# A change to a kernel

A Trainium2 kernel in raw Bass. Each change is traced through the code before it is run; then its result is given, and at the end why.

## The inputs

From the reference program:

~~~python
D_MODEL = 2048
BATCH = 1
SEQ = 256
DEPTH = 2
DEC_BATCH = 8
DEC_SEQ = 1
PAST_LEN = 2048
PAGE_SIZE = 128
N_A_LAYERS = DEPTH // 2
N_B_LAYERS = DEPTH - N_A_LAYERS
RMS_EPS = 1e-6
D_POOL = D_MODEL
POOL_WINDOWS = (2, 4, 8, 16)
N_POOL_GROUPS = len(POOL_WINDOWS)
POOL_GROUP_DIM = D_POOL // N_POOL_GROUPS
POOL_STATE = max(POOL_WINDOWS) - 1
HEAD_DIM = 128
DIL_PATTERNS = ((128, 1), (512, 4), (2048, 16))
N_DIL_GROUPS = len(DIL_PATTERNS)
HEADS_PER_GROUP = D_MODEL // 256
N_KV_HEADS = HEADS_PER_GROUP // 2
KV_DIM = N_KV_HEADS * HEAD_DIM
DIL_BLOCK = 128
MAX_WINDOW = max(w for w, _ in DIL_PATTERNS)
N_MEM = 256
MEM_HEADS = 4
MEM_HEAD_DIM = 128
MEM_DIM = MEM_HEADS * MEM_HEAD_DIM
D_FF = -(-8 * D_MODEL // (3 * 256)) * 256
kernel_name = 'yoco_pool_dilated_mem_decoder_step'
~~~

The reference program's inputs, by name, type and shape:

~~~text
x_prompt: float32 [1, 256, 2048]
x_sample: float32 [8, 1, 2048]
mem_prompt: float32 [1, 256, 2048]
state_pool: float32 [1, 8, 15, 2048]
cache_win_k: float32 [8, 2048, 4, 128]
cache_win_v: float32 [8, 2048, 4, 128]
cache_mem_k: float32 [2, 8, 256, 4, 128]
cache_mem_v: float32 [2, 8, 256, 4, 128]
norm_mix: float32 [2, 2048]
norm_mem_q: float32 [2, 2048]
norm_mem_kv: float32 [2, 2048]
norm_ffn: float32 [2, 2048]
pool_w_in: float32 [1, 2048, 2048]
pool_w_group: float32 [1, 4, 512, 512]
pool_scale: float32 [1, 2048]
pool_w_out: float32 [1, 2048, 2048]
norm_kv: float32 [2048]
w_k_shared: float32 [2048, 512]
w_v_shared: float32 [2048, 512]
dil_w_q: float32 [1, 2048, 3072]
dil_w_o: float32 [1, 1024, 2048]
mem_w_q: float32 [2, 2048, 512]
mem_w_k: float32 [2, 2048, 512]
mem_w_v: float32 [2, 2048, 512]
mem_w_o: float32 [2, 512, 2048]
ffn_w_gate: float32 [2, 2048, 5632]
ffn_w_up: float32 [2, 2048, 5632]
ffn_w_down: float32 [2, 5632, 2048]
norm_final: float32 [2048]
~~~

## The kernel

This version passes the check below. Parts that the changes do not touch are left out, as marked.

~~~python
from contextlib import ExitStack
import numpy as np
import concourse.bass as bass
from concourse import mybir
F32 = mybir.dt.float32
F32R = mybir.dt.float32r
ALU = mybir.AluOpType
ACT = mybir.ActivationFunctionType
AX = mybir.AxisListType
P = 128
D = 2048
DC = D // P
TP = 256
TS = 8
T = TP + TS
FF = 5632
FC = FF // P
MEMD = 512
NH_MEM = 4
KVH = 4
NG = 3
NH = 8
DILS = (1, 4, 16)
PAST = 2048
WIN_KEYS = 128
NST = 15
# ... lines 27 to 29 left out
BLK = 2048
NSPLIT = 4
# ... lines 32 to 34 left out
PHASES = [
    ("memload", 0, 4),
    ("xload", 0, 1),
# ... lines 38 to 48 stand in the diff
N0, G0 = {}, {}
_n = _g = 0
for _name, _nb, _ni in PHASES:
    N0[_name], G0[_name] = _n, _g
# ... lines 53 to 55 left out
TURN0, _t = {}, 0
for _name, _nb, _ni in PHASES:
    if _nb == 0:
        TURN0[_name] = _t
# ... lines 60 to 72 stand in the diff
H0 = {"p": 0, "z": 8, "m0": 16, "f0": 21, "dil": 43, "m1": 52, "f1": 57}
GEN = {"memkv0": 0, "mix0": 1, "memq0": 2, "ffn0": 3, "kv": 4, "mix1": 5, "memq1": 6, "ffn1": 7}
# ... lines 75 to 80 stand in the diff
def trunk(nc, a, o):
    (y_p, y_s, pool_p, pool_s, wk_p, wv_p, k_s, v_s, mem_k_p, mem_v_p) = o
    ctx = ExitStack()
    with ctx:
        def sb(name, shape, dt=F32):
# ... lines 86 to 94 stand in the diff
        xs_flat = sb("xs_flat", [P, DC * 2 * T])
        with nc.sbuf_tensor("hA", [P, 8, 2, T], F32R) as hA:
            pass
        hA_flat = sb("hA_flat", [P, 8 * 2 * T])
        with nc.sbuf_tensor("hB", [P, 8, 2, T], F32R) as hB:
            pass
# ... lines 101 to 108 stand in the diff
        gains = sb("gains", [P, 176])
# ... lines 110 to 113 left out
        small = sb("small", [P, 32])
# ... lines 115 to 122 stand in the diff
        siluF = tmp[:, 2 * T:4 * T].rearrange("p (m t) -> p m t", m=2)
# ... lines 124 to 130 left out
        invc = tmp[:, 2232:2296].rearrange("p (g t) -> p g t", g=4)
# ... lines 132 to 138 stand in the diff
        S = tmp[:, 0:1152]
        Pn = tmp[:, 1152:1536]
        PT = tmp[:, 1536:1920]
        Pm = tmp[:, 0:1024].rearrange("p (a q j) -> p a q j", a=2, q=2)
# ... lines 143 to 149 stand in the diff
        Vrep = tmp[:, 2064:2320].rearrange("p (b d) -> p b d", b=2)
# ... lines 151 to 160 stand in the diff
        acc_free = sem("acc_free")
        high_ready, low_ready = sem("high_ready"), sem("low_ready")
        xs_ready = sem("xs_ready")
        h_ready = sem("h_ready")
        ssq_ready, stat_ready, std_ready = sem("ssq_ready"), sem("stat_ready"), sem("std_ready")
        silu_ready = sem("silu_ready")
        zeros_ready = sem("zeros_ready")
        s_ready, s_free = sem("s_ready"), sem("s_free")
        nb_ready, e_ready, p_ready = sem("nb_ready"), sem("e_ready"), sem("p_ready")
# ... lines 170 to 177 stand in the diff
        y_stored = sem("y_stored")
        stored = [sem("stored0"), sem("stored1")]
        out_done = sem("out_done")
        vs_done = sem("vs_done")
        vrep_in = sem("vrep_in")
        def counter():
            seen = {}
            def following(eng, which):
                seen[which.name] = seen.get(which.name, 0) + 1
                eng.wait_ge(which, seen[which.name])
# ... lines 188 to 192 left out
        def quad_block(w, i, k0=0):
# ... lines 194 to 228 left out
        def raw_as(slot, nk):
            return raw[:, slot, :].rearrange("p (k c) -> p k c", k=nk)
        def cached(key, j=0):
# ... lines 232 to 236 left out
            if key == ("x", 1):
                return (V[:, :, :], mV[:, 1, :, :])[j].rearrange("p c k -> p (c k)")
# ... lines 239 to 245 stand in the diff
        def load_cached(eng, key):
# ... lines 247 to 263 left out
            else:
                src = a["cache_win_k" if kind == "dk" else "cache_win_v"][i].rearrange("t h d -> t (h d)")
                for g, d in enumerate(DILS):
                    rows = src[PAST - WIN_KEYS * d:PAST, :].rearrange("(p q) c -> p q c", q=d)[:, 0, :]
                    eng.dma_start(cached(key, g), rows).then_inc(done, 16)
# ... lines 269 to 275 stand in the diff
            rows, dst = (P, raw[:, c, :]) if c < 2 else (TS, att[0:TS, 0:D])
            g = G0["y"] + k
            banks = ab if c == 1 else acc
            src = banks[0:rows, 2 * (g % 2):2 * (g % 2) + 2, :].rearrange("p b c -> p (b c)")
            return rows, dst[:, 1024 * j:1024 * (j + 1)], src, Rc[0:rows, c:c + 1]
        block = ctx.enter_context(nc.Block())
# ... lines 282 to 300 stand in the diff
            for l in range(2):
# ... lines 302 to 338 left out
        def _(eng):
            at = [0]
# ... lines 341 to 349 stand in the diff
                    at[0] += 1
            def root(k, width=T, cols=0):
                eng.wait_ge(stat_ready, k)
                if width:
                    last = nc.scalar.activation(std[:, 0:width], ab[:, 3, 0:width], ACT.Sqrt, bias=eps[:, :], scale=1.0 / D)
                if cols:
                    last = nc.scalar.activation(stdc[:, 0:2], ab[:, 3, 300:302], ACT.Sqrt, bias=eps[:, :], scale=1.0 / D)
                if cols == 3:
                    last = nc.scalar.activation(stdc[0:TS, 2:3], ab[0:TS, 3, 302:303], ACT.Sqrt, bias=eps[0:TS, :],
                                                scale=1.0 / D)
                last.then_inc(std_ready, 1)
            def softmax_exp(parts):
                following(eng, nb_ready)
                for out, in_, b, d in parts:
                    last = nc.scalar.activation(out, in_, ACT.Exp, bias=small[:, b:b + 1], scale=SCALE,
                                                accum_out=small[:, d:d + 1])
                last.then_inc(e_ready, 1)
# ... lines 367 to 402 stand in the diff
                    n, g, turns = N0[f"f{l}g{part}"], G0[f"f{l}g{part}"], PARTS[part] // 2
# ... lines 404 to 442 left out
            for gi in range(4):
                upto(N0["grp"] + gi + 2)
                for j in range(2):
                    g = G0["grp"] + 2 * gi + j
                    eng.wait_ge(half_used, 2 * (N0["grp"] + gi) + 1 + j)
                    eng.wait_ge(h_ready, 8 + (2 * gi - 1 + j if gi else 0))
                    eng.wait_ge(acc_free, g)
                    for m in range(2):
# ... lines 451 to 458 stand in the diff
            root(STAT["kv"], T, 3)
# ... lines 460 to 466 left out
            for hp in range(4):
                for j in range(6):
                    upto(N0["dq"] + 6 * hp + j + 2)
                    if hp and j in (0, 2):
# ... lines 471 to 486 stand in the diff
            upto(N0["do"] + 2)
# ... lines 488 to 494 left out
            dil_samples_exp(0)
# ... lines 496 to 503 stand in the diff
            nc.scalar.preload_act_table(ACT.Sqrt)
            root(STAT["final"], 0, 3)
            for k in range(1, 6, 2):
                eng.wait_ge(turned, TURN0["y"] + k + 1)
# ... lines 508 to 512 left out
        def _(eng):
# ... lines 514 to 532 left out
            def xs_wait(gen):
                return lambda k: eng.wait_ge(xs_ready, 16 * GEN[gen] + k + 1)
# ... lines 535 to 592 left out
            def turn_item(g, parts):
                item_free(g)
                for rows, j, n, src in parts:
                    last = nc.tensor.transpose(acc[0:rows, 2 * (g % 2) + j // 4, (j % 4) * P:(j % 4) * P + n],
                                               src, ident[0:src.shape[0], 0:src.shape[0]])
                last.then_inc(turned, 1)
            def statistics(k, width=T, cols=0):
                eng.wait_ge(ssq_ready, k)
                for m in range(2 if width else 0):
                    last = mm(ab[:, 3, 0:width], ones[:, :], ssq[:, m, 0:width], start=m == 0, stop=m == 1)
                for c in range(cols):
                    tn = P if c < 2 else TS
                    for m in range(2):
                        last = mm(ab[0:tn, 3, 300 + c:301 + c], ssq[:, m, c * P:c * P + tn], ones[:, 0:1],
# ... lines 607 to 617 stand in the diff
                        last = mm(ab[:, h % 2, q * TP:(q + 1) * TP], qm[:, h, q * P:(q + 1) * P], mKT[:, l, h, :],
                                  start=True, stop=True)
                    last.then_inc(s_ready, 1)
                def turn_probabilities(h):
                    following(eng, p_ready)
                    for k in range(2):
                        for q in range(2):
                            last = nc.tensor.transpose(ab[:, 2, k * TP + q * P:k * TP + (q + 1) * P],
                                                       Pm[:, h % 2, q, k * P:(k + 1) * P], ident[:, :])
# ... lines 627 to 713 stand in the diff
                a_, hh, kv = (h // 2) % 2, h % 2, h // 2
                eng.wait_ge(acc_free, G0["dq"] + 3 * (h // 2) + 3)
# ... lines 716 to 730 left out
            def dil_out(h):
# ... lines 732 to 734 left out
                mm(ab[:, 3, P:TP], V[:, 1, v], PT[:, TP:TP + P], start=False, stop=True).then_inc(o_ready, 1)
            gk = G0["dk"]
            def dil_turn_keys(b):
                cached_landed(eng, ("dk", b))
# ... lines 739 to 773 stand in the diff
            def dil_last():
                dil_scores(6)
                dil_turn_keys(0)
                dil_scores(7)
# ... lines 778 to 809 stand in the diff
# ... lines 810 to 892 left out
            pair_phase("do", 8, 1, htile)
            mem_layer(1)
            for k in range(6):
# ... lines 896 to 910 left out
                last.then_inc(turned, 1)
        @block.vector
        def _(eng):
            v = nc.vector
# ... lines 915 to 925 stand in the diff
                    lo(at[0])
                    at[0] += 1
            def block_used(n, more=0, half=2):
                eng.wait_ge(half_used, more * 2 + (2 * n + half))
# ... lines 930 to 1087 left out
            def maxima(parts):
                for in_, c, ax in parts:
                    v.tensor_reduce(small[:, c + 8:c + 9], in_, ax, ALU.max)
                eng.drain()
                for i, (_, c, _) in enumerate(parts):
                    last = v.tensor_scalar(small[:, c:c + 1], small[:, c + 8:c + 9], -SCALE, None, ALU.mult)
                    if i == len(parts) - 1:
                        last.then_inc(nb_ready, 1)
            def inverses(c, n=2):
# ... lines 1097 to 1108 stand in the diff
                return v.tensor_tensor(dst[1], src, dst[0].bitcast(F32), ALU.subtract)
            def mem_attention(l):
# ... lines 1111 to 1125 left out
                def head_turned():
                    following(eng, t_ready)
# ... lines 1128 to 1150 stand in the diff
                rms(STAT[f"memq{l}"])
                upto(n + 3)
# ... lines 1153 to 1158 stand in the diff
                head_probabilities(1)
                upto(mo + 1)
# ... lines 1161 to 1192 stand in the diff
# ... lines 1193 to 1291 left out
            def dil_turned():
                following(eng, t_ready)
# ... lines 1294 to 1300 stand in the diff
# ... lines 1301 to 1326 left out
            def dil_samples_rows(q):
                eng.wait_ge(v_used, VU0["dil"] + 4 * q + 4)
                v.scalar_tensor_tensor(out=Os[:, q, :], in0=Vrep[:, q, :], scalar=small[:, 8 + q:9 + q],
                                       in1=ab[:, (3, 0)[q], 0:P], op0=ALU.mult, op1=ALU.add).then_inc(os_ready, 1)
# ... lines 1331 to 1341 left out
            eng.drain()
            dil_samples_max(0)
            dil_samples_probabilities(0)
            dil_samples_turned(0)
            dil_samples_max(1)
            dil_samples_probabilities(1)
            dil_samples_turned(1)
            eng.wait_ge(vrep_in, 16 * TS)
            dil_samples_rows(0)
            following(eng, t_ready)
            samples_out(1, NH, 0)
            dil_samples_rows(1)
            following(eng, t_ready)
            samples_out(2, NH, 1).then_inc(h_ready, 1)
            eng.drain()
            for j in range(8):
                n = N0["do"] + j
                upto(n + 2)
# ... lines 1360 to 1369 left out
        def _(eng):
            gp = nc.gpsimd
            def squares(done, width=T):
                for j in range(8):
# ... lines 1374 to 1377 left out
                    if j:
# ... lines 1379 to 1381 left out
                        eng.drain()
            def taken(g):
                eng.wait_ge(acc_free, g + 1)
            def by_item(g):
# ... lines 1386 to 1399 stand in the diff
# ... lines 1400 to 1419 left out
            eng.dma_start(mem_k_p[1, 0].rearrange("(c p) h d -> p c (h d)", p=P),
                          stage2.rearrange("p (c k) -> p c k", c=2)).then_inc(stored[1], 16)
            for j in range(2):
                taken(G0["ut"] + j)
                src, cols = (stage_m, stage_u)[j], slice(1024 * j, 1024 * (j + 1))
# ... lines 1425 to 1430 stand in the diff
            squares(by_item(G0["f0d2"]))
            taken(G0["vsh"] + 1)
            eng.dma_start(v_s.rearrange("b t h d -> (b t) (h d)"), Vsm).then_inc(vs_done, 16)
            eng.dma_start(wv_p[0].rearrange("(c p) h d -> p c (h d)", p=P), V[:, :, :]).then_inc(out_done, 16)
# ... lines 1435 to 1447 left out
            for i, (key, _) in enumerate(later):
                if i >= 5:
                    kind, b = later[i - 5][0]
                    if kind == "dk":
                        eng.wait_ge(turned, TURN0["dk"] + 2 * (b + 1))
# ... lines 1453 to 1458 stand in the diff
            squares(by_item(G0["f1d2"]))
            eng.wait_ge(out_done, 16 * 4)
            eng.wait_ge(stored[0], STORED[4])
            eng.wait_ge(stored[1], STORED[5])
# ... lines 1463 to 1491 left out
~~~

## The check

Each version is built for the chip and then run in the instruction-level simulator with its race detector on. The run must end, and the outputs must be finite and agree with the reference within bounds. A version can fail by a data race, a semaphore race, a deadlock, NaN or inf, wrong values, a read of memory that it has not written, or a refusal by the build. The simulator fills memory that was never written with NaN and refuses most reads of bytes that still belong to an earlier tile. The race detector takes semaphore waits and drains, with what follows from them, as order. Queue order serves between TensorE's matmuls and transposes, except in the row-tile case below; on another engine it does not order a compute instruction's write after an earlier compute instruction's read, whatever the distance. It also counts as data races, when nothing orders them, two engines on one PSUM bank and 32-partition quadrant, reads included; two matmuls from different row tiles of one tiling mode into one bank and quadrant; and two Pool instructions in which different Q7 cores both read or both write the same 16 partitions, the cores being counted from each operand's start partition. A wait on an engine's compute instruction covers its earlier compute instructions. Most reads of SBUF or PSUM bytes last written under another tensor's name are refused, padding included.

## Change 1, to the kernel above

~~~diff
--- before.py
+++ after.py
@@ -38,11 +38,11 @@
     ("memk0", 4, 2), ("memv0", 4, 1), ("memkt0", 0, 1),
     ("memk1", 4, 2), ("xt", 0, 5), ("st", 0, 2), ("memv1", 4, 1), ("memkt1", 0, 1),
     ("win", 16, 8), ("grp", 4, 8), ("ut", 0, 2), ("wout", 16, 8),
-    ("mq0", 4, 2), ("mk0", 0, 8), ("mo0", 4, 8),
+    ("mq0", 4, 2), ("mo0", 4, 8),
     ("f0g0", 32, 16), ("f0d0", 16, 8), ("f0g1", 32, 16), ("f0d1", 16, 8), ("f0g2", 24, 12), ("f0d2", 12, 8),
     ("ksh", 4, 2), ("vsh", 4, 2), ("kt", 0, 2),
     ("dq", 24, 12), ("dk", 0, 16), ("do", 8, 8),
-    ("mq1", 4, 2), ("mk1", 0, 8), ("mo1", 4, 8),
+    ("mq1", 4, 2), ("mo1", 4, 8),
     ("f1g0", 32, 16), ("f1d0", 16, 8), ("f1g1", 32, 16), ("f1d1", 16, 8), ("f1g2", 24, 12), ("f1d2", 12, 8),
     ("y", 0, 6),
 ]
@@ -60,13 +60,13 @@
         _t += _ni
 CACHED = [(("mem", 0), 7), (("mem", 1), 8), (("x", 0), 4), (("x", 1), 1), (("x", 2), 3), (("state", 0), 2)]
 for _l in range(2):
-    CACHED += [((f"mk{_l}", i), s) for i, s in enumerate((5, 0, 1, 2))]
-    CACHED += [((f"mv{_l}", i), s) for i, s in enumerate((3, 5, 0, 1))]
+    CACHED += [((f"mk{_l}", i), s) for i, s in enumerate((9, 10, 5, 9))]
+    CACHED += [((f"mv{_l}", i), s) for i, s in enumerate((0, 1, 2, 9))]
     if _l == 0:
         CACHED += [(("dk", b), (b - 1) % 5 if b else 6) for b in range(TS)]
         CACHED += [(("dv", b), (b + 7) % 5) for b in range(TS)]
 CACHED_SLOT = dict(CACHED)
-CACHED_LAND, _c = {}, [0] * 9
+CACHED_LAND, _c = {}, [0] * 11
 for _k, _s in CACHED:
     _c[_s] += 48 if _k[0][0] == "d" else 32 if _k == ("x", 1) else 16
     CACHED_LAND[_k] = _c[_s]
@@ -75,6 +75,7 @@
 E0 = {"m0": 0, "dil": NH_MEM + 2, "m1": NH_MEM + 2 + NH + 2}
 SC0 = {"m0": 0, "dil": TS, "m1": 2 * TS}
 VU0 = {"m0": 0, "dil": TS, "m1": 2 * TS}
+KT0 = {"m0": 0, "m1": TS}
 STORED = [16, 16, 48, 48, 64, 64]
 GAINS_IN = 16 * 7
 STAT = {"mem": 1, "mix0": 2, "memq0": 3, "ffn0": 4, "kv": 5, "memq1": 6, "ffn1": 7, "final": 8}
@@ -86,9 +87,11 @@
             return ctx.enter_context(nc.sbuf_tensor(name, shape, dt))
         def sem(name):
             return ctx.enter_context(nc.semaphore(name))
-        raw = sb("raw", [P, 2, BLK])
         whi = sb("whi", [P, NSPLIT, BLK], F32R)
-        wlo = sb("wlo", [P, NSPLIT, BLK], F32R)
+        with nc.sbuf_tensor("wlo", [P, NSPLIT, BLK], F32R) as wlo:
+            pass
+        raw = sb("raw", [P, NSPLIT, BLK])
+        kx = sb("kx", [P, 2 * BLK])
         x = sb("x", [P, DC, T])
         with nc.sbuf_tensor("xs", [P, DC, 2, T], F32R) as xs:
             pass
@@ -101,8 +104,9 @@
         att = sb("att", [P, 16 * T])
         mKT = sb("mKT", [P, 2, NH_MEM, TP])
         mV = sb("mV", [P, 2, 2, MEMD])
-        KT = sb("KT", [P, KVH, T])
-        V = sb("V", [P, 2, MEMD])
+        kv_flat = sb("kv_flat", [P, KVH * T + 2 * MEMD])
+        KT = kv_flat[:, 0:KVH * T].rearrange("p (h t) -> p h t", h=KVH)
+        V = kv_flat[:, KVH * T:KVH * T + 2 * MEMD].rearrange("p (c k) -> p c k", c=2)
         mask = sb("mask", [P, NG, 2 * P])
         ident = sb("ident", [P, P])
         ones = sb("ones", [P, P])
@@ -115,8 +119,12 @@
         tmp = sb("tmp", [P, 2360])
         qd = att[:, 0:12 * T].rearrange("p (a g h t) -> p a g h t", a=2, g=NG, h=2)
         qm = att[:, 0:4 * T].rearrange("p (h t) -> p h t", h=NH_MEM)
-        KTb = att[:, 0:2 * 12 * 129].rearrange("p (a k j) -> p a k j", a=2, k=12)
-        KTm = att[:, 4 * T:4 * T + 2048].rearrange("p (a h j) -> p a h j", a=2, h=NH_MEM)
+        def KTb(b):
+            home, at = ((kx, 0), (kx, 1548), (att, 0), (att, 1548))[b % 4]
+            return home[:, at:at + 1548].rearrange("p (k j) -> p k j", k=12)
+        def KTm(b):
+            home, at = ((kx, 0), (att, 4 * T), (kx, BLK), (hA_flat, 8 * T))[b // 2]
+            return home[:, at + (b % 2) * 1024:at + (b % 2 + 1) * 1024].rearrange("p (h j) -> p h j", h=NH_MEM)
         QzD = att[:, 3168:3936].rearrange("p (g b k h) -> p g b k h", g=NG, b=TS, k=KVH)
         QzM = att[:, 3936:4064].rearrange("p (b h c) -> p b h c", b=TS, h=NH_MEM)
         gateF = tmp[:, 0:2 * T].rearrange("p (m t) -> p m t", m=2)
@@ -132,7 +140,7 @@
         stage = att[:, 0:1024]
         stage2 = att[:, 1024:2048]
         stage_m = tmp[:, 0:1024]
-        stage_u = KT[:, :, :].rearrange("p h t -> p (h t)")[:, 0:1024]
+        stage_u = kv_flat[:, 0:1024]
         zF = tmp[:, 0:4 * T].rearrange("p (j m t) -> p j m t", j=2, m=2)
         gain_rows = att[:, 2048:2304]
         Vsm = att[0:TS, 2304:2816]
@@ -143,7 +151,6 @@
         PTm = tmp[:, 1024:1536].rearrange("p (k t) -> p k t", k=2)
         PsD = tmp[:, 0:774].rearrange("p (b g j) -> p b g j", b=2, g=NG)
         PsDf = tmp[:, 0:774].rearrange("p (b j) -> p b j", b=2)
-        PsM = tmp[:, 0:512].rearrange("p (b j) -> p b j", b=2)
         PTzD = tmp[:, 776:1544].rearrange("p (g b k h) -> p g b k h", g=NG, b=TS, k=KVH)
         PTzM = tmp[:, 1808:2064].rearrange("p (k b h c) -> p k b h c", k=2, b=TS, h=NH_MEM)
         Os = tmp[:, 1552:1808].rearrange("p (b d) -> p b d", b=2)
@@ -151,10 +158,11 @@
         std = sb("std", [P, T])
         stdc = sb("stdc", [P, 3])
         sq = sb("sq", [P, 2, T])
+        PsM = sq[:, :, 0:TP]
         acc = ctx.enter_context(nc.psum_tensor("acc", [P, 4, 512], F32))
         ab = ctx.enter_context(nc.psum_tensor("ab", [P, 4, 512], F32))
         ident_in, gains_in, mask_in = sem("ident_in"), sem("gains_in"), sem("mask_in")
-        raw_in = [sem("raw_in0"), sem("raw_in1")]
+        raw_in = [sem(f"raw_in{i}") for i in range(NSPLIT)]
         hi_ready, lo_ready = sem("hi_ready"), sem("lo_ready")
         half_used = sem("half_used")
         turned = sem("turned")
@@ -170,8 +178,10 @@
         t_ready, pt_ready = sem("t_ready"), sem("pt_ready")
         o_ready, os_ready = sem("o_ready"), sem("os_ready")
         scored = sem("scored")
+        kt_ready, kt_free = sem("kt_ready"), sem("kt_free")
+        qz_ready = sem("qz_ready")
         v_used = sem("v_used")
-        cached_in = [sem(f"cached_in{i}") for i in range(9)]
+        cached_in = [sem(f"cached_in{i}") for i in range(11)]
         y_ready = sem("y_ready")
         y_out = [sem("y_out0"), sem("y_out1")]
         rms_ready = sem("rms_ready")
@@ -239,7 +249,8 @@
             if key[0] in ("x", "state"):
                 return xs_flat[:, s * BLK:(s + 1) * BLK]
             if key[0][0] == "m":
-                return hA_flat[:, 8 * T:8 * T + BLK] if s == 5 else xs_flat[:, s * BLK:(s + 1) * BLK]
+                home, at = {5: (hA_flat, 8 * T), 9: (kv_flat, 0), 10: (kx, BLK)}.get(s, (xs_flat, s * BLK))
+                return home[:, at:at + BLK]
             if s == 6:
                 return (mKT[:, 0, 0:2, :], mKT[:, 0, 2:4, :])[j].rearrange("p h t -> p (h t)") if j < 2 else mV[:, 0, 0, :]
             return xs_flat[:, (3 * s + j) * MEMD:(3 * s + j + 1) * MEMD]
@@ -269,7 +280,7 @@
         def cached_landed(eng, key):
             eng.wait_ge(cached_in[CACHED_SLOT[key]], CACHED_LAND[key])
         def landed(eng, n, more=0):
-            eng.wait_ge(raw_in[n % 2], more * 8 + 16 * (n // 2 + 1))
+            eng.wait_ge(raw_in[n % NSPLIT], more * 4 + 16 * (n // NSPLIT + 1))
         xg = xs_flat[:, 0:DC * T].rearrange("p (m t) -> p m t", m=DC)
         def output_item(k):
             c, j = divmod(k, 2)
@@ -282,19 +293,17 @@
         @block.sync
         def _(eng):
             def load_block(n):
-                if n >= 2:
-                    eng.wait_ge(hi_ready, n - 1)
-                    eng.wait_ge(lo_ready, n - 1)
+                if n >= NSPLIT:
+                    eng.wait_ge(half_used, 2 * (n - NSPLIT + 1))
                 src = weight_source(n)
-                eng.dma_start(raw_as(n % 2, src.shape[1]), src).then_inc(raw_in[n % 2], 16)
+                eng.dma_start(raw_as(n % NSPLIT, src.shape[1]), src).then_inc(raw_in[n % NSPLIT], 16)
             def loop_blocks(name, turns, per, source):
                 with eng.Fori(0, turns) as i:
                     for j in range(per):
                         n = N0[name] + j
-                        eng.wait_ge(hi_ready, per * i + (n - 1))
-                        eng.wait_ge(lo_ready, per * i + (n - 1))
+                        eng.wait_ge(half_used, 2 * per * i + 2 * (n - NSPLIT + 1))
                         src = source(i, j)
-                        eng.dma_start(raw_as(n % 2, src.shape[1]), src).then_inc(raw_in[n % 2], 16)
+                        eng.dma_start(raw_as(n % NSPLIT, src.shape[1]), src).then_inc(raw_in[n % NSPLIT], 16)
             def cols(w, k0, nk, c):
                 return w[k0 * P:(k0 + nk) * P, bass.ds(c, 256)].rearrange("(k p) c -> p k c", p=P)
             in_loop = {}
@@ -341,9 +350,7 @@
             following = counter()
             def hi(n, more=0):
                 landed(eng, n, more)
-                if n >= NSPLIT:
-                    eng.wait_ge(half_used, more * 2 + 2 * (n - NSPLIT + 1))
-                nc.scalar.activation(whi[:, n % NSPLIT, :], raw[:, n % 2, :], ACT.Copy).then_inc(hi_ready, 1)
+                nc.scalar.activation(whi[:, n % NSPLIT, :], raw[:, n % NSPLIT, :], ACT.Copy).then_inc(hi_ready, 1)
             def upto(n):
                 while at[0] <= min(n, NBLOCKS - 1):
                     hi(at[0])
@@ -367,36 +374,40 @@
             def copy_item(g, out, in_):
                 eng.wait_ge(acc_free, g)
                 nc.scalar.copy(out, in_).then_inc(acc_free, 1)
+            def memory_keys_turned(l, b):
+                eng.wait_ge(kt_ready, KT0[f"m{l}"] + b + 1)
+                src = ab[:, 0:2, :] if b < 4 else acc[:, 2 * (G0[f"mq{l}"] % 2):2 * (G0[f"mq{l}"] % 2) + 2, :]
+                nc.scalar.copy(KTm(b).rearrange("p h j -> p (h j)"), src.rearrange("p b c -> p (b c)")).then_inc(kt_free, 1)
+            def memory_queries(l):
+                n = N0[f"mq{l}"]
+                upto(n + 2)
+                memory_keys_turned(l, 0)
+                memory_keys_turned(l, 1)
+                root(STAT[f"memq{l}"])
+                upto(n + 3)
+                memory_keys_turned(l, 2)
+                memory_keys_turned(l, 3)
             def mem_attention(l):
-                gk = G0[f"mk{l}"]
+                mo = N0[f"mo{l}"]
+                sc = 2 * (G0[f"mq{l}"] % 2)
                 def head_exp(h):
                     s = h % 2
                     softmax_exp([(Pm[:, s, q, :], ab[:, s, q * TP:(q + 1) * TP], 2 * s + q, 4 + 2 * s + q)
                                  for q in range(2)])
                 def samples_exp(q):
-                    softmax_exp([(PsM[:, q, :], ab[:, q, 0:TP], 16 + q, 20 + q)])
-                def keys(b):
-                    eng.wait_ge(turned, TURN0[f"mk{l}"] + b + 1)
-                    if b >= 2:
-                        eng.wait_ge(scored, SC0[f"m{l}"] + b - 1)
-                    copy_item(gk + b, KTm[:, b % 2].rearrange("p h j -> p (h j)"),
-                              acc[:, 2 * ((gk + b) % 2):2 * ((gk + b) % 2) + 2, :].rearrange("p b c -> p (b c)"))
-                upto(N0[f"mo{l}"])
+                    softmax_exp([(PsM[:, q, :], acc[:, sc + q, 0:TP], 16 + q, 20 + q)])
+                upto(mo)
                 head_exp(0)
                 head_exp(1)
-                upto(N0[f"mo{l}"] + 1)
-                keys(0)
+                memory_keys_turned(l, 4)
+                upto(mo + 1)
+                for b in range(5, TS):
+                    memory_keys_turned(l, b)
                 head_exp(2)
                 head_exp(3)
-                keys(1)
-                upto(N0[f"mo{l}"] + 2)
-                keys(2)
-                upto(N0[f"mo{l}"] + 3)
-                keys(3)
-                keys(4)
+                upto(mo + 2)
                 samples_exp(0)
-                for b in range(5, TS):
-                    keys(b)
+                upto(mo + 3)
                 samples_exp(1)
             def ffn(l):
                 for part in range(3):
@@ -451,8 +462,7 @@
                         c = GAIN["scale"][0] + 4 * gi + 2 * j + m
                         last = nc.scalar.activation(zF[:, j, m, :], acc[:, 2 * (g % 2) + m, 0:T], ACT.Copy, scale=gains[:, c:c + 1])
                     last.then_inc(acc_free, 1)
-            upto(N0["mq0"] + 2)
-            root(STAT["memq0"])
+            memory_queries(0)
             mem_attention(0)
             ffn(0)
             upto(N0["ksh"] + 2)
@@ -471,16 +481,16 @@
                         softmax_exp(dil)
             gk = G0["dk"]
             def dil_keys(b):
-                if b == 1:
+                if b == 2:
                     eng.wait_ge(s_ready, NH_MEM + NH)
-                if b >= 2:
-                    eng.wait_ge(scored, SC0["dil"] + b - 1)
-                nc.scalar.copy(KTb[:, b % 2, :, P].rearrange("p (g k) -> p g k", g=NG),
+                if b >= 4:
+                    eng.wait_ge(scored, SC0["dil"] + b - 3)
+                nc.scalar.copy(KTb(b)[:, :, P].rearrange("p (g k) -> p g k", g=NG),
                                KT[:, :, TP + b].rearrange("p (o k) -> p o k", o=1).to_broadcast([P, NG, KVH]))
                 for part in range(2):
                     g = gk + 2 * b + part
                     eng.wait_ge(turned, TURN0["dk"] + 2 * b + part + 1)
-                    copy_item(g, KTb[:, b % 2, 6 * part:6 * part + 6, 0:P],
+                    copy_item(g, KTb(b)[:, 6 * part:6 * part + 6, 0:P],
                               acc[:, 2 * (g % 2):2 * (g % 2) + 2, :].rearrange("p b (s c) -> p (b s) c", c=P)[:, 0:6, :])
             def dil_samples_exp(q):
                 softmax_exp([(PsDf[:, q, :], ab[:, q, 0:387], 16 + q, 20 + q)])
@@ -496,8 +506,7 @@
             for b in range(5, TS):
                 dil_keys(b)
             dil_samples_exp(1)
-            upto(N0["mq1"] + 2)
-            root(STAT["memq1"])
+            memory_queries(1)
             mem_attention(1)
             ffn(1)
             upto(NBLOCKS - 1)
@@ -607,11 +616,13 @@
                                   start=m == 0, stop=m == 1)
                 last.then_inc(stat_ready, 1)
             def mem_attention(l):
-                g = G0[f"mq{l}"]
-                h0 = H0[f"m{l}"]
-                gk = G0[f"mk{l}"]
+                n, g = N0[f"mq{l}"], G0[f"mq{l}"]
+                h0, k0 = H0[f"m{l}"], KT0[f"m{l}"]
+                sc, vo = 2 * (g % 2), 2 * ((g + 1) % 2)
                 def scores(h):
                     eng.wait_ge(acc_free, g + h // 2 + 1)
+                    if h == 0:
+                        eng.wait_ge(kt_free, k0 + 4)
                     if h >= 2:
                         eng.wait_ge(e_ready, E0[f"m{l}"] + h - 1)
                     for q in range(2):
@@ -627,87 +638,80 @@
                     last.then_inc(t_ready, 1)
                 def weigh(h):
                     following(eng, pt_ready)
-                    if h:
-                        eng.wait_ge(h_ready, h0 + h)
+                    if h >= 2:
+                        eng.wait_ge(h_ready, h0 + h - 1)
+                    o = (h % 2) * TP
                     for k in range(2):
-                        last = mm(ab[:, 3, 0:TP], mV[:, l, k, h * P:(h + 1) * P], PTm[:, k, :], start=k == 0, stop=k == 1)
+                        last = mm(ab[:, 3, o:o + TP], mV[:, l, k, h * P:(h + 1) * P], PTm[:, k, :], start=k == 0, stop=k == 1)
                     last.then_inc(o_ready, 1)
                 def turn_keys(b):
                     key = (f"mk{l}", b // 2)
                     cached_landed(eng, key)
+                    if b == 4:
+                        eng.wait_ge(acc_free, g + 1)
+                    elif b:
+                        eng.wait_ge(kt_free, k0 + b)
                     rows = cached(key).rearrange("p (b k c) -> p b k c", b=2, k=2)
-                    turn_item(gk + b, [(P, 2 * h + k, P, rows[:, b % 2, k, h * P:(h + 1) * P])
-                                       for h in range(NH_MEM) for k in range(2)])
-                def sample_scores(b):
-                    eng.wait_ge(acc_free, gk + b + 1)
-                    if b % 4 == 0:
-                        eng.wait_ge(e_ready, E0[f"m{l}"] + 3 + b // 4)
-                    r = 32 * (b % 4)
                     for h in range(NH_MEM):
-                        last = mm(ab[r:r + NH_MEM, b // 4, 0:TP], QzM[:, b, h, :],
-                                  KTm[:, b % 2, h, :], start=h == 0, stop=h == NH_MEM - 1)
-                    last.then_inc(scored, 1)
+                        for k in range(2):
+                            j = 2 * h + k
+                            dst = (ab[:, j // 4] if b < 4 else acc[:, sc + j // 4])[:, (j % 4) * P:(j % 4 + 1) * P]
+                            last = nc.tensor.transpose(dst, rows[:, b % 2, k, h * P:(h + 1) * P], ident[:, :])
+                    last.then_inc(kt_ready, 1)
+                def sample_scores(q):
+                    eng.wait_ge(qz_ready, l + 1)
+                    eng.wait_ge(kt_free, k0 + TS)
+                    for h in range(NH_MEM):
+                        for b in range(4 * q, 4 * q + 4):
+                            r = 32 * (b % 4)
+                            last = mm(acc[r:r + NH_MEM, sc + q, 0:TP], QzM[:, b, h, :], KTm(b)[:, h, :],
+                                      start=h == 0, stop=h == NH_MEM - 1)
+                            if h == NH_MEM - 1:
+                                last.then_inc(scored, 1)
                 def turn_samples(q):
                     following(eng, p_ready)
                     for k in range(2):
-                        last = nc.tensor.transpose(ab[:, 2, k * P:(k + 1) * P], PsM[:, q, k * P:(k + 1) * P], ident[:, :])
+                        last = nc.tensor.transpose(ab[:, q, k * P:(k + 1) * P], PsM[:, q, k * P:(k + 1) * P], ident[:, :])
                     last.then_inc(t_ready, 1)
-                def sample_values(b):
-                    if b % 4 == 0:
-                        following(eng, pt_ready)
-                    if b == 0:
-                        eng.wait_ge(h_ready, h0 + NH_MEM)
-                    key = (f"mv{l}", b // 2)
-                    cached_landed(eng, key)
-                    rows = cached(key).rearrange("p (b k c) -> p b k c", b=2, k=2)
-                    r = 32 * (b % 4)
+                def sample_values(q, between=None):
+                    following(eng, pt_ready)
+                    for i in range(2 * q, 2 * q + 2):
+                        cached_landed(eng, (f"mv{l}", i))
                     for k in range(2):
                         for h in range(NH_MEM):
-                            last = mm(ab[r:r + NH_MEM, (3, 0)[b // 4], 0:P], PTzM[:, k, b, h, :],
-                                      rows[:, b % 2, k, h * P:(h + 1) * P], start=k == h == 0, stop=k == 1 and h == NH_MEM - 1)
-                    last.then_inc(v_used, 1)
+                            for b in range(4 * q, 4 * q + 4):
+                                rows = cached((f"mv{l}", b // 2)).rearrange("p (b k c) -> p b k c", b=2, k=2)
+                                r = 32 * (b % 4)
+                                last = mm(acc[r:r + NH_MEM, vo + q, 0:P], PTzM[:, k, b, h, :],
+                                          rows[:, b % 2, k, h * P:(h + 1) * P], start=k == h == 0, stop=k == 1 and h == NH_MEM - 1)
+                                if k == 1 and h == NH_MEM - 1:
+                                    last.then_inc(v_used, 1)
+                        if k == 0 and between is not None:
+                            between()
                 def turn_outputs(q):
                     following(eng, os_ready)
-                    nc.tensor.transpose(ab[:, 1 + q, 0:P], Os[:, q, :], ident[:, :]).then_inc(t_ready, 1)
-                pair_item(N0[f"mq{l}"], g, 2, xtile, xs_wait(f"memq{l}"), after_first=lambda: statistics(STAT[f"memq{l}"]))
-                pair_item(N0[f"mq{l}"] + 2, g + 1, 2, xtile,
-                          halves={0: lambda: (scores(0), scores(1)), 2: lambda: turn_probabilities(0)})
+                    nc.tensor.transpose(ab[:, q, TP:TP + P], Os[:, q, :], ident[:, :]).then_inc(t_ready, 1)
+                pair_item(n, g, 2, xtile, xs_wait(f"memq{l}"), after_first=lambda: statistics(STAT[f"memq{l}"]),
+                          halves={b: lambda b=b: turn_keys(b) for b in range(4)})
+                pair_item(n + 2, g + 1, 2, xtile,
+                          halves={0: lambda: (scores(0), scores(1)), 1: lambda: turn_keys(4),
+                                  2: lambda: (turn_probabilities(0), turn_keys(5)), 3: lambda: turn_keys(6)})
                 weigh(0)
-                turn_keys(0)
+                turn_keys(7)
+                turn_probabilities(1)
                 scores(2)
-                turn_probabilities(1)
-                turn_keys(1)
                 scores(3)
+                sample_scores(0)
                 weigh(1)
-                turn_keys(2)
-                sample_scores(0)
                 turn_probabilities(2)
-                turn_keys(3)
                 sample_scores(1)
                 weigh(2)
                 turn_probabilities(3)
-                sample_scores(2)
+                turn_samples(0)
                 weigh(3)
-                turn_keys(4)
-                sample_scores(3)
-                turn_keys(5)
-                sample_scores(4)
-                turn_keys(6)
-                turn_samples(0)
-                sample_scores(5)
-                turn_keys(7)
-                sample_scores(6)
                 sample_values(0)
-                sample_scores(7)
-                sample_values(1)
-                sample_values(2)
                 turn_samples(1)
-                sample_values(3)
-                sample_values(4)
-                sample_values(5)
-                turn_outputs(0)
-                sample_values(6)
-                sample_values(7)
+                sample_values(1, lambda: turn_outputs(0))
                 turn_outputs(1)
             hd = H0["dil"]
             def dil_scores(h):
@@ -739,35 +743,40 @@
                 for part in range(2):
                     turn_item(gk + 2 * b + part, [(P, i, P, cached(("dk", b), j // 4)[:, (j % 4) * P:(j % 4 + 1) * P])
                                                   for i, j in enumerate(range(6 * part, 6 * part + 6))])
-            def dil_sample_scores(b):
-                eng.wait_ge(acc_free, gk + 2 * b + 2)
-                if b == 0:
+            def dil_sample_scores(q):
+                eng.wait_ge(acc_free, gk + 8 * q + 8)
+                if q == 0:
                     eng.wait_ge(s_free, NH)
-                r = 32 * (b % 4)
                 for g in range(NG):
                     for kv in range(KVH):
-                        last = mm(ab[r:r + NH, b // 4, g * 129:(g + 1) * 129], QzD[:, g, b, kv, :],
-                                  KTb[:, b % 2, KVH * g + kv, :], start=g == kv == 0,
-                                  stop=kv == KVH - 1, skip_group_check=True)
-                last.then_inc(scored, 1)
+                        for b in range(4 * q, 4 * q + 4):
+                            r = 32 * (b % 4)
+                            last = mm(ab[r:r + NH, q, g * 129:(g + 1) * 129], QzD[:, g, b, kv, :], KTb(b)[:, KVH * g + kv, :],
+                                      start=g == kv == 0, stop=kv == KVH - 1, skip_group_check=True)
+                            if g == NG - 1 and kv == KVH - 1:
+                                last.then_inc(scored, 1)
             def dil_turn_samples(q):
                 following(eng, p_ready)
                 for g in range(NG):
                     last = nc.tensor.transpose(ab[:, 2, g * P:(g + 1) * P], PsD[:, q, g, 0:P], ident[:, :])
                 last.then_inc(t_ready, 1)
-            def dil_sample_values(b):
-                if b % 4 == 0:
-                    following(eng, pt_ready)
-                if b == 0:
+            def dil_sample_values(q, between=None):
+                following(eng, pt_ready)
+                if q == 0:
                     eng.wait_ge(h_ready, hd + NH)
-                cached_landed(eng, ("dv", b))
-                r = 32 * (b % 4)
                 for g in range(NG):
                     for kv in range(KVH):
-                        last = mm(ab[r:r + NH, (3, 0)[b // 4], 0:P], PTzD[:, g, b, kv, :],
-                                  cached(("dv", b), g)[:, kv * P:(kv + 1) * P], start=g == kv == 0,
-                                  stop=g == NG - 1 and kv == KVH - 1)
-                last.then_inc(v_used, 1)
+                        for b in range(4 * q, 4 * q + 4):
+                            if g == kv == 0:
+                                cached_landed(eng, ("dv", b))
+                            r = 32 * (b % 4)
+                            last = mm(ab[r:r + NH, (3, 0)[q], 0:P], PTzD[:, g, b, kv, :],
+                                      cached(("dv", b), g)[:, kv * P:(kv + 1) * P], start=g == kv == 0,
+                                      stop=g == NG - 1 and kv == KVH - 1)
+                            if g == NG - 1 and kv == KVH - 1:
+                                last.then_inc(v_used, 1)
+                    if g == 1 and between is not None:
+                        between()
             def dil_turn_outputs(q):
                 following(eng, os_ready)
                 nc.tensor.transpose(ab[:, 1 + q, 0:P], Os[:, q, :], ident[:, :]).then_inc(t_ready, 1)
@@ -778,32 +787,21 @@
                 dil_turn(6)
                 dil_turn_keys(1)
                 dil_out(6)
-                dil_sample_scores(0)
                 dil_turn_keys(2)
-                dil_sample_scores(1)
                 dil_turn(7)
                 dil_turn_keys(3)
                 dil_out(7)
-                dil_sample_scores(2)
-                for b in range(3, 5):
-                    dil_turn_keys(b + 1)
-                    dil_sample_scores(b)
+                dil_sample_scores(0)
+                dil_turn_keys(4)
+                dil_turn_keys(5)
+                dil_turn_samples(0)
                 dil_turn_keys(6)
-                dil_turn_samples(0)
-                dil_sample_scores(5)
                 dil_turn_keys(7)
-                dil_sample_scores(6)
                 dil_sample_values(0)
-                dil_sample_scores(7)
+                dil_sample_scores(1)
+                dil_turn_outputs(0)
+                dil_turn_samples(1)
                 dil_sample_values(1)
-                dil_sample_values(2)
-                dil_turn_samples(1)
-                dil_sample_values(3)
-                dil_sample_values(4)
-                dil_sample_values(5)
-                dil_turn_outputs(0)
-                dil_sample_values(6)
-                dil_sample_values(7)
                 dil_turn_outputs(1)
             eng.wait_ge(ident_in, 16)
             eng.wait_ge(zeros_ready, 1)
@@ -915,11 +913,8 @@
             at = [0]
             following = counter()
             def lo(n, more=0):
-                landed(eng, n, more)
                 eng.wait_ge(hi_ready, more + (n + 1))
-                if n >= NSPLIT:
-                    eng.wait_ge(half_used, more * 2 + 2 * (n - NSPLIT + 1))
-                v.tensor_tensor(wlo[:, n % NSPLIT, :], raw[:, n % 2, :], whi[:, n % NSPLIT, :].bitcast(F32),
+                v.tensor_tensor(wlo[:, n % NSPLIT, :], raw[:, n % NSPLIT, :], whi[:, n % NSPLIT, :].bitcast(F32),
                                 ALU.subtract).then_inc(lo_ready, 1)
             def upto(n):
                 while at[0] <= min(n, NBLOCKS - 1):
@@ -1097,12 +1092,13 @@
                 following(eng, e_ready)
                 v.reciprocal(small[:, c + 12:c + 12 + n], small[:, c + 4:c + 4 + n])
                 eng.drain()
-            def head_out(h, ready):
-                v.tensor_copy(hA[:, h, 0, 0:TP], ab[:, 3, 0:TP])
-                eng.drain()
-                v.tensor_tensor(hA[:, h, 1, 0:TP], ab[:, 3, 0:TP], hA[:, h, 0, 0:TP].bitcast(F32), ALU.subtract).then_inc(h_ready, 1)
-            def samples_out(bank, heads, q):
-                src = ab[:, bank, 0:P].rearrange("p (m r) -> p r m", r=32)[:, 0:heads, :]
+            def head_out(h, at):
+                src = ab[:, 3, at:at + TP]
+                v.tensor_copy(hA[:, h, 0, 0:TP], src)
+                eng.drain()
+                v.tensor_tensor(hA[:, h, 1, 0:TP], src, hA[:, h, 0, 0:TP].bitcast(F32), ALU.subtract).then_inc(h_ready, 1)
+            def samples_out(bank, heads, q, at=0):
+                src = ab[:, bank, at:at + P].rearrange("p (m r) -> p r m", r=32)[:, 0:heads, :]
                 dst = [hA[:, 0:heads, part, TP + 4 * q:TP + 4 * q + 4] for part in range(2)]
                 v.tensor_copy(dst[0], src)
                 eng.drain()
@@ -1128,23 +1124,23 @@
                     v.tensor_copy(PTm[:, :, :].rearrange("p k t -> p (k t)"), ab[:, 2, :]).then_inc(pt_ready, 1)
                 def head_finish(h):
                     following(eng, o_ready)
-                    head_out(h, None)
+                    head_out(h, (h % 2) * TP)
                 def samples_max(q):
                     eng.wait_ge(scored, SC0[f"m{l}"] + 4 * q + 4)
-                    maxima([(ab[:, q, 0:TP], 16 + q, AX.X)])
+                    maxima([(acc[:, 2 * (g % 2) + q, 0:TP], 16 + q, AX.X)])
                 def samples_probabilities(q):
                     inverses(16 + q, 1)
                     v.tensor_scalar(PsM[:, q, :], PsM[:, q, :], small[:, 28 + q:29 + q], None, ALU.mult).then_inc(p_ready, 1)
                 def samples_turned(q):
                     following(eng, t_ready)
-                    cols = ab[:, 2, 0:2 * P].rearrange("p (k m r) -> p k m r", k=2, r=32)
+                    cols = ab[:, q, 0:2 * P].rearrange("p (k m r) -> p k m r", k=2, r=32)
                     dst = PTzM.rearrange("p k b h c -> p k b (h c)")
                     for k in range(2):
                         last = v.tensor_copy(dst[:, k, 4 * q:4 * q + 4, 0:16:NH_MEM + 1], cols[:, k, :, 0:NH_MEM])
                     last.then_inc(pt_ready, 1)
                 def samples_rows(q):
                     eng.wait_ge(v_used, VU0[f"m{l}"] + 4 * q + 4)
-                    v.tensor_copy(Os[:, q, :], ab[:, (3, 0)[q], 0:P]).then_inc(os_ready, 1)
+                    v.tensor_copy(Os[:, q, :], acc[:, 2 * ((g + 1) % 2) + q, 0:P]).then_inc(os_ready, 1)
                 eng.wait_ge(stored[0], STORED[2 if l == 0 else 4])
                 eng.wait_ge(stored[1], STORED[3 if l == 0 else 5])
                 upto(n + 2)
@@ -1153,6 +1149,7 @@
                 queries(0)
                 v.memset(QzM, 0.0)
                 v.memset(PTzM, 0.0)
+                upto(mo)
                 head_max(0)
                 head_max(1)
                 head_probabilities(0)
@@ -1161,32 +1158,32 @@
                 head_turned()
                 queries(1)
                 eng.drain()
-                v.tensor_copy(QzM.rearrange("p b h c -> p (h c) b")[:, 0:16:NH_MEM + 1, :], qm[:, :, TP:T])
+                v.tensor_copy(QzM.rearrange("p b h c -> p (h c) b")[:, 0:16:NH_MEM + 1, :], qm[:, :, TP:T]).then_inc(qz_ready, 1)
                 head_finish(0)
                 head_turned()
                 head_max(2)
                 head_max(3)
-                head_finish(1)
                 head_probabilities(2)
                 head_probabilities(3)
+                samples_max(0)
+                head_finish(1)
+                head_turned()
+                samples_probabilities(0)
                 upto(mo + 2)
-                head_turned()
+                samples_max(1)
                 head_finish(2)
                 head_turned()
+                samples_turned(0)
+                samples_probabilities(1)
                 head_finish(3)
                 upto(mo + 3)
-                samples_max(0)
-                samples_probabilities(0)
-                samples_turned(0)
-                samples_max(1)
-                samples_probabilities(1)
                 samples_turned(1)
                 samples_rows(0)
                 following(eng, t_ready)
-                samples_out(1, NH_MEM, 0)
+                samples_out(0, NH_MEM, 0, TP)
                 samples_rows(1)
                 following(eng, t_ready)
-                samples_out(2, NH_MEM, 1).then_inc(h_ready, 1)
+                samples_out(1, NH_MEM, 1, TP).then_inc(h_ready, 1)
                 eng.drain()
             def mem_layer(l):
                 mem_attention(l)
@@ -1294,7 +1291,7 @@
                 v.tensor_copy(PT[:, :], ab[:, 3, 0:384]).then_inc(pt_ready, 1)
             def dil_finish(h):
                 following(eng, o_ready)
-                head_out(h, None)
+                head_out(h, 0)
             steps = [lambda h: (dil_max(h), dil_probabilities()), lambda h: None,
                      lambda h: (dil_turned(), dil_max(h + 1), dil_probabilities()), lambda h: dil_finish(h), lambda h: dil_turned(), lambda h: dil_finish(h + 1)]
             for hp in range(4):
@@ -1386,14 +1383,22 @@
                 return lambda j: taken(g + j)
             def load_memory_rows(l):
                 eng.wait_ge(half_used, 2 * N0[f"mq{l}"])
-                load_cached(eng, (f"mk{l}", 0))
+                load_cached(eng, (f"mk{l}", 2))
+                eng.wait_ge(kt_ready, KT0[f"m{l}"] + 2)
+                load_cached(eng, (f"mk{l}", 3))
                 eng.wait_ge(half_used, 2 * (N0[f"mq{l}"] + 4))
-                for i in range(1, 4):
+                for i in range(3):
+                    load_cached(eng, (f"mv{l}", i))
+                eng.wait_ge(kt_ready, KT0[f"m{l}"] + TS)
+                load_cached(eng, (f"mv{l}", 3))
+            def load_first_keys(l):
+                if l == 0:
+                    eng.wait_ge(stored[0], STORED[2])
+                    eng.wait_ge(stored[1], STORED[3])
+                else:
+                    eng.wait_ge(half_used, 2 * N0["do"] + 1)
+                for i in range(2):
                     load_cached(eng, (f"mk{l}", i))
-                load_cached(eng, (f"mv{l}", 0))
-                for i in range(1, 4):
-                    eng.wait_ge(turned, TURN0[f"mk{l}"] + 2 * i)
-                    load_cached(eng, (f"mv{l}", i))
             later = [(key, s) for key, s in CACHED if key[0][0] == "d" and key != ("dk", 0)]
             squares(lambda j: taken(G0["memload"] + 3), TP)
             taken(G0["xload"])
@@ -1425,6 +1430,7 @@
                 eng.dma_start(pool_p[0, 0, :, cols], src[0:NST, :]).then_inc(stored[j], 16)
                 eng.dma_start(pool_s[0, :, NST - 1, cols], src[NST:NST + TS, :]).then_inc(stored[j], 16)
             eng.dma_start(pool_s[0, :, 0:NST - 1, :], a["state_pool"][0, :, 1:NST, :]).then_inc(out_done, 16)
+            load_first_keys(0)
             squares(by_item(G0["wout"]))
             load_memory_rows(0)
             squares(by_item(G0["mo0"]))
@@ -1453,6 +1459,7 @@
                     else:
                         eng.wait_ge(v_used, VU0["dil"] + b + 1)
                 load_cached(eng, key)
+            load_first_keys(1)
             squares(by_item(G0["do"]))
             load_memory_rows(1)
             squares(by_item(G0["mo1"]))
~~~

### Trace

1. Hunks in order, no judgement.
- PHASES drops mk0/mk1. CACHED slots for mk/mv move to 9, 10, 5, 9 and 0, 1, 2, 9, with 11 counters. KT0 is new.
- raw grows to 4 slots on wlo's bytes; kx is new; KT and V become views of kv_flat.
- KTb cycles over 4 homes and KTm has 8. stage_u moves to kv_flat, PsM to sq.
- Semaphores: raw_in ×4, kt_ready, kt_free, qz_ready, cached_in ×11.
- landed, load_block, loop_blocks, hi and lo change their waits.
- ACT: memory_keys_turned, memory_queries, a new mem_attention order, and dil_keys with depth 4.
- PE: mem_attention is reordered, sample scores and values are interleaved over b, and dil_last is reordered.
- DVE: the head_out offset and samples_out column, and the mem_attention order.
- Pool: load_first_keys and the load_memory_rows waits.

2. Space. Old raw + whi + wlo = 16 + 32 + 32 KiB. New whi + raw/wlo + kx = 32 + 32 + 16 KiB. kv_flat has 1056 + 1024 = 2080 floats, the old sum. There is no growth. Seven more semaphores stand against the 256 on the core, of which some are reserved.

3. Does raw over wlo race or read a foreign name? DMA writes raw; hi reads raw and increments `hi_ready`; lo waits `hi_ready` n+1, reads raw and writes wlo over it. PE reads wlo under the name wlo. Load 4 waits `half_used` 2, so both halves of block 0 are used; load 7 waits 8. `landed` for n=4 waits raw_in[0] ≥ 32. In a loop of 4 blocks per turn, more=4 adds 16 to one slot's count, matching one load per slot. The load's wait carries whi's release through `landed` to hi. Closed.

4. Do cached slots overlap live data in m0? Slot 9 holds mk0 (keys 0, 1), then mk3 after `kt_ready` 2, then mv3 after `kt_ready` 8. Slot 10 is kx[2048:], and KTm(4) overwrites it after `kt_ready` 5, past keys 2 and 3. Slot 5 at hA_flat 8T holds keys 4 and 5; KTm(6) comes there after `kt_ready` 7. KTm(2), KTm(3) occupy att 1056..3103, below QzM at 3936. Each overwrite sits behind its reader's increment.

5. Does memory attention on PE, ACT and DVE complete? Keys 0..3 use ab banks 0, 1: `turn_keys(3)` waits kt_free 3, and ACT frees key 2 after `upto(n + 3)`, which needs only block n used. Key 4 waits `acc_free` g+1, then keys 5, 6, 7 wait kt_free 5, 6, 7. ACT frees 4 before `upto(mo + 1)`, which needs block n+1. `sample_scores(0)` waits kt_free 8 and qz_ready; neither depends on it. Probabilities are produced as head 0..3, samples 0, 1, and PE consumes p_ready in that order. t_ready is consumed as heads 0..3, samples 0, samples 1, outputs 0, outputs 1; PE's `between` puts `turn_outputs(0)` after `turn_samples(1)`, as DVE asks.

6. Is there a bank clash in ab bank 3, where weigh(1) writes columns 256..511 while head_finish(0) reads 0..255? weigh(1) follows the second pt_ready. DVE issues `head_finish(0)` before that `head_turned()`, and a wait covers earlier work on that engine. weigh(2) and weigh(3) follow head_finish(1) and head_finish(2) in the same manner. Sample scores use acc banks sc+q and values vo+q, so two q's stay in separate banks. Interleaved b's use output partitions 32·(b%4), each with its own `start`, and the Trainium skill's PSUM page makes the zero region bank × quadrant. Closed.

7. PsM in sq: gp's squares for memq end before ssq_ready, and the next ones wait on mo items, which PE issues after turning the samples. No overlap.

8. dil keys. KTb(2) and KTb(3) enter att after `s_ready` 12. KTb(4) reuses kx 0 after `scored` 8+1, which is the last matmul of b=0 (g=2, kv=3). `dil_sample_scores(0)` waits acc_free gk+8, reached when ACT has copied b=0..3 without needing scored. Then turn_keys(4), turn_keys(5) and `dil_turn_samples(0)` proceed. `dil_sample_scores(1)` waits gk+16, reached after keys 7. ACT's exact lines around key 4 are partly left out.

9. Does the tail of dil_last agree with DVE? PE now issues:
`dil_sample_values(0)`, `dil_sample_scores(1)`, `dil_turn_outputs(0)`, `dil_turn_samples(1)`, `dil_sample_values(1)`, `dil_turn_outputs(1)`.
`dil_turn_outputs` opens with `following(eng, os_ready)`. m0 has consumed 2, so the wait is os_ready ≥ 3. The third increment comes from `dil_samples_rows(0)` on DVE. DVE's printed order is `dil_samples_max(1)`, `dil_samples_probabilities(1)`, `dil_samples_turned(1)`, `eng.wait_ge(vrep_in, 16 * TS)`, `dil_samples_rows(0)`.

10. Can DVE reach rows(0) without `dil_turn_samples(1)`? After scores(1), `scored` is 16, so max(1), ACT's `dil_samples_exp(1)` and probabilities(1) complete. `dil_samples_turned(1)` must take the transposed probabilities that PE's `dil_turn_samples(1)` signals by t_ready. Its body is left out, but its increment is the pt_ready that `dil_sample_values(1)` follows, and it consumes ab bank 2. That transpose sits behind `dil_turn_outputs(0)` on PE. So PE waits for os_ready 3, DVE waits for t_ready, and t_ready waits for PE. The old order had `dil_turn_samples(1)` before `dil_turn_outputs(0)`, with values in between. The new `between` parameter, which would place the output transpose inside values(1), is never passed in dil_last.

11. Other place: `load_first_keys(1)` waits only `half_used` 2·N0["do"]+1 and then overwrites kv_flat 0..2047. The wv_p store reads V there and signals out_done, whose printed wait is at the end. The Trainium skill's DMA page gives no order between two DMAs on one queue. Whether a left-out Pool line waits on out_done cannot be seen. This load needs the do phase to start, which lies after step 10's point.

12. Weighing. The cycle of steps 9 and 10 holds on every schedule and stands before the do blocks, so the possible race of step 11 is not reached. The forecast is a run that stops in the dilated sample section, with PE on os_ready and DVE on t_ready.

Verdict before the run: it deadlocks (chance of passing: 4 in 100).

### Result

The version deadlocked.

~~~text
DeadlockException: Deadlock detected!
simulate(): machine quiescent with 27 timeline(s) still parked — deadlock:
  core 0 I-1277: parked on SemWait { wait: SyncWait { sync_type: semaphore, id: 103, ant_name: Some("raw_in0"), wait_mode: sem_ge_imm, wait_value: Some(928), wait_reg: None }, receive_overhead_ns: 8 }
  core 0 I-13758: parked on SemWait { wait: SyncWait { sync_type: semaphore, id: 126, ant_name: Some("t_ready"), wait_mode: sem_ge_imm, wait_value: Some(18), wait_reg: None }, receive_overhead_ns: 7 }
[cut]
~~~

## Trying a fix

Steps 9 and 10 found it. Before `dil_samples_turned(1)`, `t_ready` has 8 increments from m0, 8 from dil heads and 1 from samples 0; the printed wait for 18 is that of `dil_samples_turned(1)`, meant for `dil_turn_samples(1)`, which stands behind `dil_turn_outputs(0)`. The `raw_in0` wait for 928 belongs to block 228. The message is cut.

~~~diff
--- before.py
+++ after.py
@@ -800,7 +800,6 @@
                 dil_sample_values(0)
                 dil_sample_scores(1)
-                dil_turn_outputs(0)
                 dil_turn_samples(1)
-                dil_sample_values(1)
+                dil_sample_values(1, lambda: dil_turn_outputs(0))
                 dil_turn_outputs(1)
             eng.wait_ge(ident_in, 16)
~~~

`t_ready` 18 now needs only `p_ready`, so DVE reaches `dil_samples_rows(0)` and raises `os_ready` before the output transpose inside values(1). That transpose writes ab bank 1, whose scores are consumed, while values(1) fill bank 0. The order matches the memory section. The remaining risk is step 11: the overwrite of V in `load_first_keys(1)` is now reached, and the order of the `wv_p` store may rest on left-out lines. Chance of passing: 84 in 100.

The patched version passed the check.

The run confirms that the new order ends, and the check found no second fault behind the hang; it was not run on a chip. The patch cures the fault and keeps the change's interleaving; output 0's transpose moves into values(1). The pass shows no race at step 11.

## Why change 1 failed

The rule is in the code: each engine runs its queue in order, so a semaphore wait must not stand before the instruction that its own producer needs. Before the change, `dil_turn_samples(1)` preceded `dil_turn_outputs(0)` on PE, in DVE's order. The Trainium skill's hang page lists unsatisfiable waits as a cause, so a chip would hang too (not run).

The trace in hindsight. The forecast was right. Steps 9 and 10 decided it, naming os_ready 3 and the t_ready behind it.

Step 5 is false at "after `upto(n + 3)`, which needs only block n used": the load of block n+3 waits `half_used` 2·n, so blocks through n-1. The conclusion of that step stands.

Step 10 took the body of `dil_samples_turned(1)` from left-out lines; the parked t_ready 18 confirms its wait. Step 8 left ACT's order around key 4 open; the stop after 17 t_ready, with DVE past `dil_samples_probabilities(1)`, settles that the keys got through.

Step 11's doubt over `load_first_keys(1)` rested on left-out Pool lines. Two DMAs on one queue are not wholly without order: within one ring a later packet's write comes after an earlier packet's read, though nothing is ordered across engines. The patched version keeps those lines and passed the race detector, so either that ring order or a left-out wait probably covers them.

To carry over. When instructions that wait on or raise semaphores are reordered on one engine, list the producing and consuming order of each shared semaphore on both engines side by side, including a partner whose sequence the diff leaves unchanged.
